# A change to a kernel

A Trainium2 kernel in Tile. Each change is traced through the code before it is run; then its result is given, and at the end why.

## The inputs

From the reference program:

~~~python
D_MODEL = 2048
BATCH = 1
SEQ = 256
DEPTH = 1
GDN_HEADS = 8
GDN_HEAD_DIM = 128
GDN_WIDTH = GDN_HEADS * GDN_HEAD_DIM
GDN_CONV = 4
GDN_CHUNK = 64
MOBA_HEADS = 8
MOBA_HEAD_DIM = 128
MOBA_WIDTH = MOBA_HEADS * MOBA_HEAD_DIM
MOBA_BLOCK = 256
MOBA_TOPK = 3
MOBA_QBLOCK = 64
ROPE_THETA = 500000.0
ROPE_DIM = MOBA_HEAD_DIM // 4
D_FF = 5632
FFN_CONV = 3
NORM_EPS = 1e-6
NEG_INF = -1e30
IN_SPLITS = (3 * GDN_WIDTH, GDN_HEADS, GDN_HEADS, GDN_WIDTH, 3 * MOBA_WIDTH, D_MODEL, D_MODEL)
IN_DIM = sum(IN_SPLITS)
kernel_name = "hybrid_gdn_moba_convffn"
_drawn_inputs = setup_inputs
def setup_inputs(seed: int = 0) -> dict:
    key = jax.random.key(seed)
    ks = jax.random.split(key, 20)
    f32 = jnp.float32
    L = DEPTH
    def nrm(k, shape, scale):
        return jax.random.normal(k, shape, f32) * scale
    x = nrm(ks[0], (BATCH, SEQ, D_MODEL), 1.0)
    positions = jnp.broadcast_to(jnp.arange(SEQ, dtype=jnp.int32), (BATCH, SEQ))
    ln1 = 1.0 + nrm(ks[1], (L, D_MODEL), 0.02)
    w_in = nrm(ks[2], (L, D_MODEL, IN_DIM), D_MODEL ** -0.5)
    gdn_conv = nrm(ks[3], (L, GDN_CONV, 3 * GDN_WIDTH), GDN_CONV ** -0.5)
    gdn_a_log = jnp.log(jax.random.uniform(ks[4], (L, GDN_HEADS), f32, 1.0, 16.0))
    dt = jnp.exp(jax.random.uniform(ks[5], (L, GDN_HEADS), f32, math.log(1e-3), math.log(1e-1)))
    gdn_dt_bias = dt + jnp.log(-jnp.expm1(-dt))
    gdn_norm = 1.0 + nrm(ks[6], (L, GDN_HEAD_DIM), 0.02)
    w_branch_a = nrm(ks[7], (L, GDN_WIDTH, D_MODEL), GDN_WIDTH ** -0.5)
    w_branch_b = nrm(ks[8], (L, MOBA_WIDTH, D_MODEL), MOBA_WIDTH ** -0.5)
    w_out = nrm(ks[9], (L, D_MODEL, D_MODEL), D_MODEL ** -0.5)
    ln2 = 1.0 + nrm(ks[10], (L, D_MODEL), 0.02)
    w_up = nrm(ks[11], (L, D_MODEL, 2 * D_FF), D_MODEL ** -0.5)
    ffn_conv = nrm(ks[12], (L, FFN_CONV, 2 * D_FF), FFN_CONV ** -0.5)
    ffn_conv_bias = nrm(ks[13], (L, 2 * D_FF), 0.01)
    w_down = nrm(ks[14], (L, D_FF, D_MODEL), D_FF ** -0.5)
    final_norm = 1.0 + nrm(ks[15], (D_MODEL,), 0.02)
    return {"x": x, "positions": positions, "ln1": ln1, "w_in": w_in, "gdn_conv": gdn_conv,
            "gdn_a_log": gdn_a_log, "gdn_dt_bias": gdn_dt_bias, "gdn_norm": gdn_norm,
            "w_branch_a": w_branch_a, "w_branch_b": w_branch_b, "w_out": w_out, "ln2": ln2,
            "w_up": w_up, "ffn_conv": ffn_conv, "ffn_conv_bias": ffn_conv_bias,
            "w_down": w_down, "final_norm": final_norm}
def setup_inputs(seed=0):
    import zlib
    import numpy as np
    out = dict(_drawn_inputs(seed))
    spreads = {}
    factors = {'ln1': 4.473, 'gdn_norm': 8.0, 'ln2': 13.867, 'ffn_conv_bias': 27.179, 'final_norm': 7.54}
    for name, (base, spread) in spreads.items():
        noise = np.random.default_rng([zlib.crc32(name.encode()), seed]).standard_normal(out[name].shape)
        drawn = base * np.exp(spread * noise) if base else spread * noise
        out[name] = jnp.asarray(drawn.astype(out[name].dtype))
    for name, factor in factors.items():
        out[name] = (out[name] * factor).astype(out[name].dtype)
    return out
~~~

## The kernel

This version passes the check below. Parts that the changes do not touch are left out, as marked.

~~~python
import math
from contextlib import ExitStack, nullcontext
from fractions import Fraction
import numpy as np
import concourse.bass as bass
import concourse.tile as tile
from concourse import mybir
from concourse._compat import with_exitstack
F32 = mybir.dt.float32
F32R = mybir.dt.float32r
I32 = mybir.dt.int32
AF = mybir.ActivationFunctionType
ALU = mybir.AluOpType
AX = mybir.AxisListType
PSUM = bass.MemoryType.PSUM
P = 128
T = 256
D = 2048
KD = D // P
H = 8
KB = H
DFF = 5632
NF = DFF // P
EPS = 1e-6
EVERY = 1700
ROOM = 2300
TABLE = 1220
ISSUE = 560
MORE = 11
LAND = 5200
TABLES = (AF.Exp, AF.Sigmoid, AF.Silu, AF.Sqrt, AF.Sin)
PLACE = {"v": 8}
TURN = 48
TURNED = (11,)
KICKS = {"gate": (7,), "br": (0,), "up": (1, 23)}
ATT_SCALE = 128 ** -0.5
CONST_FIELDS = [
    ("ident", 128), ("nm", 128), ("mb", 4 * 32), ("nm3", 3 * 128), ("invf", 1), ("rows", 160),
]
def const_array():
# ... lines 41 to 45 left out
    rows = np.zeros((16, 8, 2, 80))
# ... lines 47 to 54 left out
    return np.concatenate([c[n].reshape(P, -1) for n, _ in CONST_FIELDS], axis=1).astype(np.float32)
def pi_parts(scale, n):
    out = []
    two_pi = Fraction("6.283185307179586476925286766559005768394338798750211641949889")
    rest = two_pi * Fraction(scale)
    for i in range(n - 1):
        e = math.floor(math.log2(float(rest))) - 11
        q = Fraction(2) ** e
        part = (rest // q) * q
        out.append(float(part))
        rest -= part
    out.append(float(np.float32(float(rest))))
    return out
@with_exitstack
def layer_kernel(ctx: ExitStack, tc: tile.TileContext, w_first, xT, pos, cst, vec, convw, ffw, bdv,
                 w_gdn, w_bd, w_moba, w_mv, w_gate, w_ba, w_bb, w_o, w_up, w_dn, fnorm, out):
    nc = tc.nc
    pe, sp = nc.tensor, nc.sync
    class Metered:
        def __init__(self, eng, name, per, each):
            self.eng, self.name, self.per, self.each, self.table = eng, name, per, each, None
        def __getattr__(self, op):
            f = getattr(self.eng, op)
            def run(*args, **kw):
                n = max([a.free_size() for a in (*args, *kw.values()) if hasattr(a, "free_size")], default=0)
                if op == "reciprocal":
                    n *= 6
                if op == "dma_start":
                    n = ISSUE
                func = [a for a in (*args, *kw.values()) if isinstance(a, type(AF.Exp)) and a in TABLES]
                extra = TABLE if func and func[0] != self.table else 0
                self.table = func[0] if func else self.table
                met(self.name, n * self.per + self.each, extra)
                return f(*args, **kw)
            return run
    pool = Metered(nc.gpsimd, "pool", 1.0, 0)
    act, dve = Metered(nc.scalar, "act", 0.87, 110), Metered(nc.vector, "dve", 1.03, 60)
    keep = ctx.enter_context(tc.tile_pool(name="keep", bufs=1))
    wst = ExitStack()
    wpool = wst.enter_context(tc.tile_pool(name="wpool", bufs=2))
    def r3(t, b):
        return t.rearrange("p (a b) -> p a b", b=b)
    def mmg(ps, pairs, start=True, stop=True, **kw):
        n = len(pairs)
        for i, (a, b) in enumerate(pairs):
            pe.matmul(ps, a, b, start=(start and i == 0), stop=(stop and i == n - 1), **kw)
    quick, bg, load, clock, ready = [], [], {"dve": 0.0, "act": 0.0, "pool": 0.0}, [0.0], {}
    def met(name, n, more=0.0):
        load[name] += n + more
    def landed():
        return clock[0] + load["pool"] + LAND
    def step(jobs, it):
        old = dict(load)
        said = next(it, bg)
        if said is bg:
            jobs.remove(it)
        ready[id(it)] = clock[0] + max([load[e] for e in ("dve", "act") if load[e] > old[e]], default=0.0)
        if said == "land":
            ready[id(it)] = max(ready[id(it)], landed())
    def tick():
        clock[0] += EVERY
        for e in load:
            load[e] = max(load[e] - EVERY, 0.0)
        for jobs, most, soon_ in ((quick, ROOM + 1000, EVERY), (bg, ROOM, 0)):
            for it in list(jobs):
                if max(load["dve"], load["act"]) < most and ready.get(id(it), 0.0) <= clock[0] + soon_:
                    step(jobs, it)
    def flushed(jobs):
        while jobs:
            step(jobs, jobs[0])
    spent, mark = [0], [None]
    stream, made, gone, due, passed = [], [], set(), [0], [0]
    def pump():
        while len(made) < min(due[0], 2 * len(stream)):
            n, h = divmod(len(made), 2)
            if n > 1 and (n - 2, h) not in gone:
                return
            t = stream[n]
            if h == 0 and "raw" not in t:
                t["raw"] = fetch(t["src"])
            with tc.issue_after(t["after"]) if "after" in t else nullcontext():
                made.append(load_half(t["raw"], h, **t["how"]))
    taken = [0]
    def take():
        n = taken[0]
        taken[0] += 1
        due[0] = 2 * n + 4
        passed[0] = 0
        pump()
        return n, made[2 * n:2 * n + 2]
    def main_mm(ps, a, b, start, stop):
        mark[0] = pe.matmul(ps, a, b, start=start, stop=stop, skip_group_check=True).ins
        passed[0] += b.free_size()
        if passed[0] >= 6144:
            due[0] = 2 * taken[0] + 3
            pump()
        spent[0] += 215 if b.free_size() > T else 108
        if spent[0] >= EVERY:
            spent[0] = 0
            tick()
    def low(hi, lo, src, eng=None):
        return (eng or dve).tensor_tensor(lo, src, hi.bitcast(F32), op=ALU.subtract)
    def split(hi, lo, src):
        highs.append(act.copy(hi, src))
        return low(hi, lo, src)
    def three(ah, al, bh, bl):
        return [(ah, bh), (ah, bl), (al, bh)]
    lows, highs, again = [], [], []
    HALF = 1024
    def halves(at, into=None):
        return into or [wpool.tile([P, HALF + 64], F32R, name=t, tag=t, bufs=4)[:, at:at + HALF] for t in ("wh", "wl")]
    def fetch(src):
        raw = wpool.tile([P, 2048], F32, name="wraw", tag="wraw", bufs=3)
        sp.dma_start(raw, src)
        return raw
    def load_w(src, into=(None, None), piece=HALF, raw=None, at=0):
        raw = raw or fetch(src)
        return [load_half(raw, h, piece, at, into[h]) for h in range(2)]
    def load_half(raw, h, piece=HALF, at=0, into=None):
        wh, wl = halves(at, into)
        for o in range(0, HALF, piece):
            lows.append(split(wh[:, o:o + piece], wl[:, o:o + piece], raw[:, h * HALF + o:h * HALF + o + piece]))
        return wh, wl
    def cut(w, o, n):
        return [t[:, o % HALF:o % HALF + n] for t in w[o // HALF]]
    vc = keep.tile([P, 33], F32, name="vc")
    ln2v, gnv = vc[:, 16:32], vc[:, 32:33]
    ffv = keep.tile([P, 88, 4], F32, name="ffv")
    ones = keep.tile([P, P], F32, name="ones")
    pool.memset(ones, 1.0)
    epst = keep.tile([P, 1], F32, name="epst")
    act.activation(epst, ones[:, 0:1], AF.Identity, scale=EPS)
    pst = [None, None, None]
    class Parts:
        def __init__(self, pool, kt, name, turned=0, **kw):
            self.kt = kt
            self.flat = pool.tile([P, kt * 2 * T + turned * (64 + len(TURNED) * T)], F32R, name=name, **kw)
            self.all = self.flat[:, :kt * 2 * T].rearrange("p (k s t) -> p k s t", s=2, t=T)
        def one(self, k, a, turn=False):
            if turn and a and k in TURNED:
                o = self.kt * 2 * T + TURN + TURNED.index(k) * T
                return self.flat[:, o:o + T]
            return self.all[:, k, a, :]
        def two(self, k, a):
            return self.all[:, k:k + 2, a, :]
    def psum_pools(mm, sd):
        if pst[2]:
            pst[2].close()
        pst[2] = ExitStack()
        pst[0] = pst[2].enter_context(tc.tile_pool(name="ps_mm", bufs=mm, space=PSUM, reuse_waits="tile"))
        pst[1] = pst[2].enter_context(tc.tile_pool(name="ps_sd", bufs=sd, space=PSUM, reuse_waits="tile"))
    psum_pools(3, 5)
    def mmt(name):
        return pst[0].tile([P, 2, T], F32, name=name, tag="mm")
    def sdt(name):
        return pst[1].tile([P, 512], F32, name=name, tag="sd")
    def block(ps, j, nw, x, kt, k0=0, k1=None, turn=False):
        n, w = nw
        for k in range(k0, k1 or kt):
            o = (k + (j * kt if kt == H else 0)) * P
            wh, wl = cut(w, o, P)
            for w_, a in ((wh, 0), (wh, 1), (wl, 0)):
                main_mm(ps[:, j], w_, x.one(k, a, turn), j == k == a == 0 and w_ is wh,
                        k == kt - 1 and w_ is wl)
            if (o + P) % HALF == 0:
                gone.add((n, o // HALF))
    def chunk(x, kt, name, steps=((0, 0, None), (1, 0, None)), c=None):
        ps = mmt("ps_" + name)
# ... lines 223 to 235 left out
    def join(dst, ps, r):
        with tc.high_priority():
            dve.tensor_tensor(dst, ps, r, op=ALU.mult)
    def scaled(xv, lnv, k, x, eng=None):
        for j in range(xv.shape[1]):
            if eng is dve:
                dve.tensor_scalar(x.one(k + j, 0), xv[:, j, :], lnv[:, k + j:k + j + 1], None, op0=ALU.mult)
            else:
                act.activation(x.one(k + j, 0), xv[:, j, :], AF.Identity, scale=lnv[:, k + j:k + j + 1])
            dve.scalar_tensor_tensor(x.one(k + j, 1), xv[:, j, :], lnv[:, k + j:k + j + 1],
                                     x.one(k + j, 0).bitcast(F32), op0=ALU.mult, op1=ALU.subtract)
    def rstd(parts, tp, name, r=None):
        ps = sdt(name)[:, :T]
        mmg(ps, [(ones, t) for t in parts])
        r = r or tp.tile([P, T], F32, name=name)
        act.activation(r, ps, AF.Sqrt, bias=epst, scale=1.0 / D)
        dve.reciprocal(r, r)
        return r
    def both(r):
        return r[:, None, :].to_broadcast([P, 2, T])
    hst = ExitStack()
    hp = hst.enter_context(tc.tile_pool(name="hp", bufs=1, side="right"))
    hc = Parts(hp, KD, "hc", 1, tag="hc")
    gts = [keep.tile([P, 2, T], F32, name=f"gt{c}") for c in range(2)]
    front = ExitStack()
    fk = front.enter_context(tc.tile_pool(name="fk", bufs=1))
    n1 = ExitStack()
    g = n1.enter_context(tc.tile_pool(name="n1", bufs=1, side="right"))
    first = g.tile([P, 16 + KD * 6 * P], F32, name="first")
# ... lines 265 to 278 left out
    sq = [g.tile([P, 4, T], F32, name=f"sq1_{i}") for i in range(4)]
# ... lines 280 to 301 left out
    wbd = g.tile([P, KD, 16], F32, name="wbd")
    sp.dma_start(wbd, w_bd)
    bd = fk.tile([16, 2], F32, name="bd")
    sp.dma_start(bd, bdv)
    cwv = fk.tile([P, 24, 4], F32, name="cwv")
    sp.dma_start(cwv, convw)
    csize = sum(n for _, n in CONST_FIELDS)
    ct = fk.tile([P, csize], F32, name="ct")
    sp.dma_start(ct, cst)
    C, o = {}, 0
    for n, s in CONST_FIELDS:
        C[n] = ct[:, o:o + s]
# ... lines 314 to 331 left out
    R1 = fk.tile([P, T], F32, name="R1")
# ... lines 333 to 335 left out
    def pair(w, i):
        return [w[2 * i], w[2 * i + 1]]
    def tiles(srcs, **how):
        for t in srcs:
            stream.append({"src": t, "how": how})
    def values(gr):
        tiles([w_mv[2 * gr + q] for q in range(4)], at=PLACE["v"])
# ... lines 343 to 361 left out
    z0 = fk.tile([16, T], F32, name="z0")
# ... lines 363 to 365 left out
    ea = fk.tile([16, 1], F32, name="ea")
    gc = fk.tile([16, T], F32, name="gc")
    CS = fk.tile([P, 2, P], F32, name="CS")
    cols = fk.tile([P, 7, 16], F32, name="cols")
    n1.close()
    ya = fk.tile([P, H, T], F32, name="ya")
    yb = fk.tile([P, H, T], F32, name="yb")
    gl_st = ExitStack()
    dr = gl_st.enter_context(tc.tile_pool(name="dr", bufs=2, space=bass.MemoryType.DRAM))
    gl = gl_st.enter_context(tc.tile_pool(name="gl", bufs=2, reuse_waits="tile"))
    m_st = ExitStack()
    m = m_st.enter_context(tc.tile_pool(name="m", bufs=2, reuse_waits="tile"))
    gdn_st = ExitStack()
    g = gdn_st.enter_context(tc.tile_pool(name="g", bufs=2, side="right", reuse_waits="tile"))
    def rotary():
        while not left:
            yield
        posi = m.tile([P, 32], I32, name="posi", tag="pT_")
        pool.dma_start(posi, pos)
        yield "land"
        ang = m.tile([P, 32], F32, name="ang", tag="s_")
# ... lines 387 to 389 left out
        qn = m.tile([P, 32], F32, name="qn", tag="s_")
        MAGIC = 1.5 * 2 ** 23
        def turns(src, scale):
            with late():
                dve.tensor_scalar(qn, src, 1.0 / (2 * math.pi * scale), MAGIC, op0=ALU.mult, op1=ALU.add)
            dve.tensor_scalar(qn, qn, -MAGIC, None, op0=ALU.add)
        def less(dst, part):
            dve.scalar_tensor_tensor(dst, qn, -part, dst, op0=ALU.mult, op1=ALU.add)
        lo1 = m.tile([P, 32], F32, name="lo1", tag="pT_")
        lo2 = m.tile([P, 32], F32, name="lo2", tag="pT_")
# ... lines 400 to 426 left out
        cs = m.tile([P, 2, 32], F32, name="cs_", tag="s_")
# ... lines 428 to 439 left out
    def decay():
        nz, ez, den, sv, s2, pv, spv, gt = (m.tile([16, T], F32, name=n, tag=t) for n, t in (
            ("nz", "qk0"), ("ez", "qk0"), ("den", "qk1"), ("sv", "qk1"), ("s2", "s_"), ("pv", "s_"),
            ("spv", "pT_"), ("gt", "pT_")))
        for o in (32, 64, 96):
            dve.tensor_tensor(z0, z0, s[o:o + 16, :], op=ALU.add)
        yield
        dve.tensor_tensor(z0, z0, R1[:16, :], op=ALU.mult)
        zb = gc
        dve.tensor_scalar(zb, z0, bd[:, 0:1], None, op0=ALU.add)
        dve.scalar_tensor_tensor(nz, zb, -1.0, zb, op0=ALU.mult, op1=ALU.min)
        yield
        act.activation(ez, nz, AF.Exp)
        act.activation(ea, bd[:, 1:2], AF.Exp)
        yield
        act.activation(beta, z0, AF.Sigmoid)
        yield
        dve.tensor_scalar(den, ez, 2.0, None, op0=ALU.add)
        dve.reciprocal(den, den)
        yield
        dve.tensor_tensor(sv, ez, den, op=ALU.mult)
        dve.tensor_tensor(s2, sv, sv, op=ALU.mult)
        dve.tensor_scalar(pv, s2, 1.0 / 15, None, op0=ALU.mult)
        for n in (13, 11, 9, 7, 5, 3):
            if n in (13, 7):
                yield
            dve.scalar_tensor_tensor(pv, pv, 1.0 / n, s2, op0=ALU.add, op1=ALU.mult)
        yield
        dve.scalar_tensor_tensor(pv, pv, 1.0, sv, op0=ALU.add, op1=ALU.mult)
        dve.tensor_scalar(spv, zb, 0.0, None, op0=ALU.max)
        dve.scalar_tensor_tensor(spv, pv, 2.0, spv, op0=ALU.mult, op1=ALU.add)
        yield
        dve.tensor_scalar(gt, spv, ea, -1.0, op0=ALU.mult, op1=ALU.mult)
        for i in range(2):
            dve.tensor_tensor_scan(gc[:, i * P:(i + 1) * P], ones[:16, :], gt[:, i * P:(i + 1) * P], 0.0,
                                   op0=ALU.mult, op1=ALU.add)
        yield
        pool.dma_start(dG, gc)
        rem = m.tile([16, P], F32, name="rem", tag="qk0")
        dve.tensor_scalar(rem, gc[:, :P], gc[:, P - 1:P], -1.0, op0=ALU.subtract, op1=ALU.mult)
        yield "land"
        left.append(rem)
    pt_ = []
    def turned_in(rem):
        pt = sdt("pt_cols")
        pt_.append(pt)
        for i in range(2):
            pe.transpose(pt[:, i * 16:i * 16 + 16], gc[:, i * P:(i + 1) * P], ident[:16, :16])
            pe.transpose(pt[:, 48 + i * 16:64 + i * 16], beta[:, i * P:(i + 1) * P], ident[:16, :16])
        pe.transpose(pt[:, 32:48], rem, ident[:16, :16])
        for i in range(2):
            pe.transpose(pt[:, 80 + 16 * i:96 + 16 * i], R1[:16, i * P:(i + 1) * P], ident[:16, :16])
    def turned_out():
        pt = pt_.pop()
        dve.tensor_copy(cols.rearrange("p a b -> p (a b)"), pt[:, :112])
        dve.tensor_scalar(cols[:, 0:2, :].rearrange("p a b -> p (a b)"), pt[:, :32], -1.0, None, op0=ALU.mult)
    left, early, ended, joined, turned, seen, clear = [], [], [], [], [], [], []
    order_st = ExitStack()
    def conv_turns(t, ps, b0, to=None, now=True):
        def begin():
            un = g.tile([P, 2, T], F32, name="un", bufs=1)
            join(un, ps, R1b)
            return un
        if now:
            flushed(quick)
            un_ = begin()
        def turns():
            un = un_ if now else begin()
            joined.append(ps)
            yield
            for j in range(2):
                act.activation(t[:, j, :], un[:, j, :], AF.Identity, scale=cwv[:, b0 + j, 3:4])
            yield
            for j in range(2):
                w = cwv[:, b0 + j, :]
                for d in (1, 2, 3):
                    dve.scalar_tensor_tensor(t[:, j, d:], un[:, j, :T - d], w[:, 3 - d:4 - d], t[:, j, d:],
                                             op0=ALU.mult, op1=ALU.add)
                yield
            if to is None:
                act.activation(t, t, AF.Silu)
            else:
                act.activation(to, t.rearrange("p j (b c) -> p j b c", c=64), AF.Silu)
        return turns()
    def soon(f):
        def turns():
            yield
            f()
        quick.append(turns())
    dG = dr.tile([16, T], F32, name="dG", bufs=1)
    dS = dr.tile([2, 32, T], F32, name="dS", bufs=1)
    S1 = fk.tile([P, 2, P], F32, name="S1")
    S2 = fk.tile([P, 2, P], F32, name="S2")
    UB = fk.tile([P, 2, 2, P], F32, name="UB")
    for t in (S1, S2, UB):
        pool.memset(t, 0.0)
    def dram(t, offset, *ap):
        return bass.AP(tensor=t.tensor, offset=t.offset + offset, ap=[list(x) for x in ap])
    def wait(n):
        for _ in range(n):
            yield
    def late():
        return tc.issue_after(lows[-1].ins)
    def gdn(h0, kq, v):
        while h0 == 0 and (not left or convs[0]):
            yield
        gam = g.tile([P, 2, 3, P], F32, name="gam", bufs=1)
        pool.dma_start(gam[:, :, 0:2, :].rearrange("p j a b -> p j (a b)"), dram(dG, (8 + h0) * T, (0, P), (T, 2), (1, T)))
        sq = g.tile([P, 2, T], F32, name="sqq", bufs=1)
        act.activation(sq, kq[:, 1], AF.Square)
        yield
        kqh = g.tile([P, 2, 2, T], F32R, name="kqh", bufs=1)
        kql = g.tile([P, 2, 2, T], F32R, name="kql", bufs=1)
# ... lines 553 to 570 left out
        st = gl.tile([P, 8, 4], F32, name="st", bufs=3)
        jk = g.tile([P, P], F32, name="jk", bufs=1)
        pq = sdt("ssq")[:, :P]
        pe.transpose(pq, sq[:, 0, :P], ident)
        if left:
            turned_out()
            left.clear()
        dve.tensor_tensor(gam[:, :, 0::2, :], gam[:, :, 0:2, :], nm[:, None, None, :].to_broadcast([P, 2, 2, P]), op=ALU.add)
        def norms(i, d):
            for j in range(2):
                dve.scalar_tensor_tensor(jk, d[j], 1.0, ident, op0=ALU.mult, op1=ALU.mult,
                                         accum_out=st[:, 1, 2 * i + j:2 * i + j + 1])
# ... lines 583 to 588 left out
        dve.tensor_tensor(st[:, 3, :].rearrange("p (a b) -> p a b", b=2),
                          st[:, 3, :].rearrange("p (a b) -> p a b", b=2), cols[:, 3:5, h0:h0 + 2], op=ALU.mult)
        for j in range(2):
            c = 8 + h0 + j
            for q, a in enumerate((0, 2, 1)):
                act.activation(gam[:, j, q, :], gam[:, j, q, :], AF.Exp, bias=cols[:, a, c:c + 1])
        yield
        aq0 = gl.tile([P, 2, 2, T], F32, name="aq0")
        aq1 = gl.tile([P, 2, 2, P], F32, name="aq1")
        for j in range(2):
            gv = gam[:, j, 0:2, :].rearrange("p a b -> p (a b)")
            dve.scalar_tensor_tensor(aq0[:, j], p0[j], st[:, 3, j:j + 1], gv[:, None, :].to_broadcast([P, 2, T]),
                                     op0=ALU.mult, op1=ALU.mult)
        rt2 = gl.tile([P, 2, 2], F32, name="rt2")
# ... lines 603 to 616 left out
        vb = gl.tile([P, 2, 2, P], F32, name="vb")
        for i in range(2):
            for b in range(2):
                act.mul(vb[:, i, b], pvt[:, 2 * i + b], rt2[:, i, b:b + 1])
        dA = dr.tile([4, P + 1, P], F32, name="dA")
        pool.dma_start(dA[0:2, :P].rearrange("j s c -> s j c"), aq0[:, :, 0, :P])
        pool.dma_start(dA[2:4, :P].rearrange("j s c -> s j c"), aq1[:, :, 0, :])
        while 2 * len(early) < h0:
            yield
        X = gl.tile([P, 160], F32, name="X", bufs=1)
        pool.tensor_copy(X, C["rows"])
        yield "land"
        dC = dr.tile([16, 32, 32], F32, name="dC")
        for e in range(2):
            pool.dma_start(dC[8 * e:8 * e + 8], dram(dA, e * 32 * (P + 1), (64 * (P + 1), 8), (P, 32), (1, 32)))
        yield "land"
        Xa = gl.tile([P, 33 * 32], F32, name="Xa", bufs=1)
        pool.dma_start(Xa[:, :1024], dram(dC, 0, (1024, 16), (0, 8), (1, 1024)))
        yield "land"
        pool.memset(r3(Xa, 33)[:, :, 0:1], -1.0)
        yield
        Xd = X.rearrange("p (e x) -> p e x", e=2)[:, :, :64].rearrange(
            "p e (r c) -> p e r c", c=32)
        Ad = Xa.rearrange("p (e x) -> p e x", e=2)[:, :, :512].rearrange("p e (m c) -> p e m c", c=32)
        for i in range(1, 16):
            tm = gl.tile([P, 2, 2, 16], F32, name="tm", tag="tm", bufs=1)
# ... lines 643 to 648 left out
        dX = dr.tile([16, 256], F32, name="dX")
        pool.dma_start(dX.rearrange("q (a r c) -> (q a) r c", r=2, c=16), X1)
        yield
        while 2 * len(seen) < h0:
            yield
        for q in range(4):
            pool.dma_start(S1[32 * q:32 * q + 32, :, 32 * q:32 * q + 32],
                           dram(dA, q * 64 * (P + 1) + 32, (P, 32), (2 * (P + 1) * P, 2), (1, 32)))
        def rows(dst, w, a, neg):
            tm = gl.tile([P, 2, 16, 16], F32, name="tw", tag="tm", bufs=1)
            dve.tensor_tensor(tm, w[:, :, None, :].to_broadcast([P, 2, 16, 16]),
                              a.rearrange("p m c -> p c m")[:, None].to_broadcast([P, 2, 16, 16]), op=ALU.mult)
            dve.tensor_reduce(dst, tm, axis=AX.X, op=ALU.add, negate=neg)
        W = gl.tile([P, 2, 16], F32, name="W", bufs=1)
        rows(W, X0, r3(Xa[:, :512], 32)[:, :, 16:], True)
        yield "land"
        Xr = gl.tile([P, 16, 16], F32, name="Xr", bufs=1)
# ... lines 666 to 669 left out
        dE = dr.tile([16, 32, 32], F32, name="dE")
        for e in range(2):
            pool.dma_start(dram(dE, 512 * e, (1024, 16), (64, 8), (1, 64)), X[:, 64 * e:64 * e + 64])
        early.append(h0)
        yield "land"
        E = gl.tile([P, 2, 2, 32], F32, name="E", bufs=1)
        while 2 * len(ended) < h0:
            yield
        pool.dma_start(E.rearrange("p e i c -> p (e i) c"), dram(dE, 0, (32, P), (4096, 4), (1, 32)))
        for j in range(2):
            pool.dma_start(S2[64 * j:64 * j + 64, :, 64 * j:64 * j + 64],
                           dram(dA, j * (P + 1) * P + 64, (P, 64), (2 * (P + 1) * P, 2), (1, 64)))
        yield "land"
        Et = gl.tile([P, 2, 32], F32, name="Et", bufs=1)
        dve.transpose(Et, E[:, 0])
        for b in range(2):
            for q in range(4):
                pool.dma_start(UB[32 * q:32 * q + 32, :, b, 32 * q:32 * q + 32],
                               dram(dE, q % 2 * 8192 + q // 2 * 2048 + b * 1024, (32, 32), (4096, 2), (1, 32)))
            yield
        there = landed()
        py = r3(sdt("py")[:, :64], 32)
        for i in range(2):
            pe.matmul(py[:, i], S1[:, i], Et[:, i], start=True, stop=True)
        yield
        seen.append(h0)
        Y = gl.tile([P, 2, 4, 32], F32, name="Y", bufs=1)
        dve.tensor_tensor(Y, py[:, :, None, :].to_broadcast([P, 2, 4, 32]),
                          r3(C["mb"], 32)[:, None].to_broadcast([P, 2, 4, 32]), op=ALU.mult)
# ... lines 699 to 710 left out
        u = gl.tile([P, 4, P], F32, name="u", bufs=1)
        def apart(i, b, pw):
            for j in range(2):
                act.copy(u[64 * b:64 * b + 64, 2 * i + j, :], pw[64 * j:64 * j + 64, :])
        for i in range(2):
# ... lines 716 to 718 left out
            w0 = gl.tile([P, P], F32, name="w0", bufs=1)
            act.copy(w0, p0_)
            apart(i, 0, p0_)
            yield
            pz = sdt("z0")[:, :P]
            pe.matmul(pz, S2[:, i], w0, start=True, stop=True)
            yield
            dve.tensor_tensor(vb[:, i, 1], vb[:, i, 1], pz, op=ALU.subtract)
            yield
            p1_ = sdt("w1")[:, :P]
            pe.matmul(p1_, UB[:, i, 1], vb[:, i, 1], start=True, stop=True)
            yield
            apart(i, 1, p1_)
            yield
            if i == 0:
# ... lines 734 to 738 left out
                    for b in range(2):
                        o = slice(64 * j, 64 * j + 64)
                        dve.tensor_tensor(vb[o, 1, b], vb[o, 1, b], pr[64 * b:64 * b + 64, j, :], op=ALU.subtract)
                yield
        ended.append(h0)
        po = r3(sdt("po"), P)
        for j in range(2):
# ... lines 746 to 748 left out
        ot = gl.tile([P, 4, P], F32, name="ot", bufs=1)
# ... lines 750 to 757 left out
        yield
        for p in range(4):
            act.mul(ot[:, p], po[:, p], st[:, 7, p:p + 1])
        yield
        pot = r3(sdt("pot"), T)
        for i in range(2):
            for j in range(2):
                pe.transpose(pot[:, j, i * P:(i + 1) * P], ot[:, 2 * i + j, :], ident)
        yield
        yv = ya[:, h0:h0 + 2, :]
        dve.scalar_tensor_tensor(yv, pot, gnv, yv, op0=ALU.mult, op1=ALU.mult)
    def moba(h0, q, k, v):
        X_ = m.tile([P, 2, P], F32, name="X_", bufs=1)
        Xc = m.tile([P, 2, P], F32, name="Xc", bufs=1)
        Xs = m.tile([P, 2, P], F32, name="Xs", bufs=1)
        def each(f):
            for a, t in enumerate((q, k)):
                for b in range(2):
                    f(t[16 * b:16 * b + 16].rearrange("p j t -> p (j t)"), b, slice(64 * a, 64 * a + 64))
# ... lines 777 to 794 left out
        def largest(j):
            s_ = m.tile([P, 3 * P], F32, name="s_")
            mx = m.tile([P, 4], F32, name="mx")
            dve.tensor_tensor(s_, pss[j][:, :3 * P], C["nm3"], op=ALU.add)
            dve.tensor_reduce(mx[:, 0:1], s_[:, :T], axis=AX.X, op=ALU.max)
            dve.tensor_reduce(mx[:, 1:2], s_[:, T:], axis=AX.X, op=ALU.max)
            dve.tensor_scalar(mx[:, 0:2], mx[:, 0:2], -ATT_SCALE, None, op0=ALU.mult)
            ss.append(s_)
            mxs.append(mx)
        def exps(j):
            s_, mx = ss[j], mxs[j]
            act.activation(s_[:, :T], s_[:, :T], AF.Exp, bias=mx[:, 0:1], scale=ATT_SCALE, accum_out=mx[:, 2:3])
            act.activation(s_[:, T:], s_[:, T:], AF.Exp, bias=mx[:, 1:2], scale=ATT_SCALE, accum_out=mx[:, 3:4])
        def share(j):
            s_, mx = ss[j], mxs[j]
            dve.reciprocal(mx[:, 2:4], mx[:, 2:4])
            dve.tensor_scalar(s_[:, :T], s_[:, :T], mx[:, 2:3], None, op0=ALU.mult)
            dve.tensor_scalar(s_[:, T:], s_[:, T:], mx[:, 3:4], None, op0=ALU.mult)
# ... lines 813 to 819 left out
        share(0)
        yield
        share(1)
        yield
        pps = []
        for j in range(2):
            s_ = ss[j]
# ... lines 827 to 832 left out
        for j in range(2):
            pT = m.tile([P, 3 * P], F32, name="pT_")
# ... lines 835 to 837 left out
        py = r3(sdt("py_b"), T)
# ... lines 839 to 847 left out
    def need(n):
        while len(joined) < n:
            step(quick, quick[0])
    def delta(gr):
        h0 = 2 * gr
        kq = g.tile([P, 2, 2, T], F32, name="kq", bufs=1)
        v = g.tile([P, 4, 2 * 64], F32, name="v", bufs=1)
        vt = g.tile([P, 2, T], F32, name="vt", bufs=1)
        vd = v.rearrange("p b (j c) -> p j b c", c=64)
        if gr == 0:
            order_st.enter_context(tc.manual_schedule(engines={
                mybir.EngineType.DVE, mybir.EngineType.Activation, mybir.EngineType.Pool,
                mybir.EngineType.PE}))
            load.update(dve=2400.0, act=0.0, pool=0.0)
            bg.append(decay())
            def first_convs():
                yield from conv_turns(kq[:, 1], ps_q0, h0, now=False)
                yield from conv_turns(kq[:, 0], ps_k0, 8 + h0, now=False)
                while not pv_:
                    yield
                yield from conv_turns(vt, pv_[0], 16 + h0, vd, now=False)
                convs.clear()
                convs.append(False)
            pv_ = []
# ... lines 872 to 886 left out
    def queries(gr):
        qk = []
        for a in range(2):
            if gr == 0:
                need(2 + a)
            ps = chunk(hc, KD, "moba")
            t = m.tile([P, 2, T], F32, name=f"qk{a}")
            join(t, ps, R1b)
            qk.append(t)
        return qk
    def values_of():
        ps = [mmt("ps_v").rearrange("p a b -> p (a b)") for _ in range(2)]
        for q_ in range(4):
            n, w = take()
            for h in range(2):
                for i in range(2):
                    s = slice(i * P, (i + 1) * P)
                    for k in range(2 * h, 2 * h + 2):
                        a = q_ * 4 + k
                        wh, wl = cut(w, k * 512, 512)
                        main_mm(ps[i], hc.one(a, 0)[:, s], wh, a == 0, False)
                        main_mm(ps[i], hc.one(a, 0)[:, s], wl, False, False)
                        main_mm(ps[i], hc.one(a, 1)[:, s], wh, False, a == KD - 1)
                gone.add((n, h))
        v4 = m.tile([P, 2, 2 * T], F32, name="v_")
        for i in range(2):
            act.mul(v4[:, i, :], ps[i], cols[:, 5 + i, 0:1])
        return v4
    def attend(gr, qk, v4):
        bg.append(moba(2 * gr, *qk, v4[:, :, (gr % 2) * T:(gr % 2 + 1) * T]))
    delta(0)
    qk = queries(0)
    v4 = values_of()
    attend(0, qk, v4)
    delta(1)
    attend(1, queries(1), v4)
# ... lines 923 to 925 left out
    v4 = values_of()
    attend(2, qk, v4)
    attend(3, queries(3), v4)
    def gate(c, t):
        join(t, chunk(hc, KD, "gate", c=c), R1b)
        soon(lambda: act.activation(t, t, AF.Sigmoid))
# ... lines 932 to 937 left out
    gp = y_st.enter_context(tc.tile_pool(name="gp", bufs=1, side="right", reuse_waits="tile"))
    more = gp.tile([P, MORE, 2, T], F32, name="gts")
# ... lines 940 to 946 left out
    gq = y_st.enter_context(tc.tile_pool(name="gq", bufs=1, side="right", reuse_waits="tile"))
    last = gq.tile([P, 14 - MORE, 2, T], F32, name="gtl")
    gts += [last[:, c] for c in range(14 - MORE)]
    for c in range(2 + MORE, 16):
        gate(c, gts[c])
    flushed(quick)
    order_st.close()
    yp = y_st.enter_context(tc.tile_pool(name="yp", bufs=1, side="right", reuse_waits="tile"))
    yc = []
    for t, nm_ in ((ya, "a"), (yb, "b")):
        yc.append(Parts(yp, H, "yc" + nm_))
        for i in range(4):
            s = slice(2 * i, 2 * i + 2)
            act.copy(yc[-1].two(2 * i, 0), t[:, s])
            low(yc[-1].two(2 * i, 0), yc[-1].two(2 * i, 1), t[:, s], pool)
    front.close()
    m_st = ExitStack()
    m = m_st.enter_context(tc.tile_pool(name="mp", bufs=1, reuse_waits="tile"))
    m.tile([P, 8], F32, name="before_mc")
    mc = Parts(m, KD, "mc")
    for c in range(8):
        bts = [yp.tile([P, 2, T], F32, name="bt", bufs=3) for _ in range(2)]
        join(bts[0], chunk(yc[0], H, "br", c=2 * c), gts[c])
        ps = chunk(yc[1], H, "br")
# ... lines 971 to 982 left out
    bkeep = bk.enter_context(tc.tile_pool(name="bkeep", bufs=1, side="right", reuse_waits="tile"))
    bp = ExitStack()
    b = bp.enter_context(tc.tile_pool(name="b", bufs=2, reuse_waits="tile"))
    xst = ExitStack()
    xp = xst.enter_context(tc.tile_pool(name="xp", bufs=1, side="right", reuse_waits="tile"))
    xt = xp.tile([P, 8, KD, 32], F32, name="xt")
    R2 = bkeep.tile([P, T], F32, name="R2")
    sqa = b.tile([P, 2, T], F32, name="sqa", bufs=1)
    h2 = Parts(hp, KD, "h2", 1, tag="hc")
    for c in range(8):
        steps = ((0, 0, KD - 2), (1, 0, 8), (0, KD - 2, KD), (1, 8, KD))
        ps = chunk(mc, KD, "wo", c=c, **({} if c else dict(steps=steps)))
        if c % 2 == 0:
            xb = b.tile([P, 4, T], F32, name="xb")
            sp.dma_start(xb, xT[:, 2 * c:2 * c + 4, :])
        xc = xb[:, c % 2 * 2:c % 2 * 2 + 2]
        dve.tensor_tensor(xc, xc, ps, op=ALU.add)
# ... lines 1000 to 1002 left out
        else:
            sq = b.tile([P, 2, T], F32, name="sq2")
# ... lines 1005 to 1014 left out
    b = bk.enter_context(tc.tile_pool(name="b2", bufs=2, reuse_waits="tile"))
    xn = b.tile([P, 2, 4, KD, 32], F32, name="xn", bufs=1)
# ... lines 1017 to 1021 left out
    ak = bk.enter_context(tc.tile_pool(name="ak", bufs=1, side="right", reuse_waits="tile"))
    acts = ak.tile([P, NF, T], F32, name="acts")
    for c in range(NF):
        ps = chunk(h2, KD, "up", c=c)
        un = b.tile([P, 2, T], F32, name="unf")
        join(un, ps, R2b)
        t = b.tile([P, 2, T], F32, name="cvf")
# ... lines 1029 to 1034 left out
        sg = b.tile([P, T], F32, name="sg")
        act.activation(sg, t[:, 0, :], AF.Silu)
        pool.tensor_tensor(acts[:, c, :], sg, t[:, 1, :], op=ALU.mult)
    fw = ak.tile([P, D], F32, name="fw")
    act.dma_start(fw, fnorm.to_broadcast([P, D]))
    pst[2].close()
    ps_d = ctx.enter_context(tc.tile_pool(name="ps_d", bufs=1, space=PSUM, reuse_waits="tile"))
    pd = [[ps_d.tile([P, 512], F32, name=f"pd{i}_{n}") for n in range(4)] for i in range(2)]
    order = [(1, 2), (1, 3)] + [(0, n) for n in range(4)] + [(1, 0), (1, 1)]
    def residual(i, n):
        t = pd[i][n].rearrange("p (k r d) -> p k r d", r=4, d=32)
        dve.tensor_tensor(t, t, xn[:, i, :, 4 * n:4 * n + 4].rearrange("p r k d -> p k r d"), op=ALU.add)
    LAST = 4
    wl = {}
    tail = Parts(hp, KD, "tail", 1, tag="hc").flat[:, :8192].rearrange("p (t k n) -> p t k n", t=2, k=2)
    def down(i, n, k, stop=False, o=0, w_=512):
        ah, al, w = wl[k]
        s = slice(i * P, (i + 1) * P)
        mmg(pd[i][n][:, o:o + w_], three(ah[:, s], al[:, s], *cut(w, n * 512 + o, w_)), start=(k == 0), stop=stop,
            skip_group_check=True)
    for k in range(NF):
        last = k >= NF - LAST
        ab = LAST if last else 2
        ah = b.tile([P, T], F32R, name="ah", tag="ah" + "L" * last, bufs=ab)
        al = b.tile([P, T], F32R, name="al", tag="al" + "L" * last, bufs=ab)
# ... lines 1060 to 1062 left out
        wl[k] = (ah, al, load_w(w_dn[k], into))
# ... lines 1064 to 1069 left out
    for i in range(2):
        sm = b.tile([P, 8], F32, name="sm")
        ots = []
        pieces = [(n, 0, 512) for n in range(4)]
        for q, (n, o, w_) in enumerate(pieces):
            for k in range(NF - LAST, NF):
                down(i, n, k, k == NF - 1, o, w_)
            if o == 0:
                scr = b.tile([P, 512], F32, name="scr")
                ots.append(b.tile([P, 512], F32, name="ot_", bufs=5))
# ... lines 1080 to 1099 left out
def blocks(w, cw=P):
    k, n = w.shape
    return w.reshape(k // P, P, n // cw, cw).transpose(2, 1, 0, 3).reshape(n // cw, P, k // P * cw)
def kernel(x, positions, ln1, w_in, gdn_conv, gdn_a_log, gdn_dt_bias, gdn_norm, w_branch_a, w_branch_b,
           w_out, ln2, w_up, ffn_conv, ffn_conv_bias, w_down, final_norm):
    import concourse.bacc as bacc
    from concourse.bass_utils import run_bass_kernel_spmd
    def cols(v):
        return np.asarray(v).reshape(-1, P).T
    def by_group(*ws):
        n = ws[0].shape[0] // 2
        return np.stack([w.reshape(n, 2, P, -1) for w in ws], axis=1).reshape(2 * n * len(ws), P, -1)
    def by_pair(w):
        return w.reshape(-1, 2, P, w.shape[2]).transpose(0, 2, 1, 3).reshape(w.shape[0] // 2, P, -1)
    x, w_in = np.asarray(x), np.asarray(w_in)[0]
    W = H * P
# ... lines 1116 to 1125 left out
    arrays = {
        "first": np.concatenate([ln1c, first], axis=1),
        "xT": xT,
        "pos": np.tile(np.asarray(positions).reshape(8, 32), (16, 1)),
# ... lines 1130 to 1134 left out
        "bdv": np.stack([np.tile(np.asarray(gdn_dt_bias)[0], 2), np.tile(np.asarray(gdn_a_log)[0], 2)], axis=1),
# ... lines 1136 to 1149 left out
    for name, a in arrays.items():
        a = np.ascontiguousarray(a)
        ins[f"in_{name}"] = a
        args.append(nc.dram_tensor(f"in_{name}", a.shape, mybir.dt.from_np(a.dtype), kind="ExternalInput").ap())
    args.append(nc.dram_tensor("out_0", (T, D), F32, kind="ExternalOutput").ap())
# ... lines 1155 to 1159 left out
~~~

## The check

Each version is built for the chip and then run in the instruction-level simulator with its race detector on. The run must end, and the outputs must be finite and agree with the reference within bounds. A version can fail by a data race, a semaphore race, a deadlock, NaN or inf, wrong values, a read of memory that it has not written, or a refusal by the build. The simulator fills memory that was never written with NaN and refuses most reads of bytes that still belong to an earlier tile. Tile gives a tile its slot at its first write; tiles of one tag take their slots in the order in which the code first writes them, while other ready work may be reordered; a deadlock over slots is found when the kernel is built. The race detector takes semaphore waits and drains, with what follows from them, as order. Queue order serves between TensorE's matmuls and transposes, except in the row-tile case below; on another engine it does not order a compute instruction's write after an earlier compute instruction's read, whatever the distance. It also counts as data races, when nothing orders them, two engines on one PSUM bank and 32-partition quadrant, reads included; two matmuls from different row tiles of one tiling mode into one bank and quadrant; and two Pool instructions in which different Q7 cores both read or both write the same 16 partitions, the cores being counted from each operand's start partition. A wait on an engine's compute instruction covers its earlier compute instructions. Most reads of SBUF or PSUM bytes last written under another tensor's name are refused, padding included.

## Change 1, to the kernel above

~~~diff
--- before.py
+++ after.py
@@ -23,11 +23,13 @@
 NF = DFF // P
 EPS = 1e-6
 EVERY = 1700
-ROOM = 2300
+ROOM = 3300
 TABLE = 1220
 ISSUE = 560
-MORE = 11
-LAND = 5200
+MORE = 12
+WAIT = 2
+W1 = 1
+LAND = 4700
 TABLES = (AF.Exp, AF.Sigmoid, AF.Silu, AF.Sqrt, AF.Sin)
 PLACE = {"v": 8}
 TURN = 48
@@ -71,8 +73,8 @@
     nc = tc.nc
     pe, sp = nc.tensor, nc.sync
     class Metered:
-        def __init__(self, eng, name, per, each):
-            self.eng, self.name, self.per, self.each, self.table = eng, name, per, each, None
+        def __init__(self, eng, name, per, each, least=0):
+            self.eng, self.name, self.per, self.each, self.least, self.table = eng, name, per, each, least, None
         def __getattr__(self, op):
             f = getattr(self.eng, op)
             def run(*args, **kw):
@@ -84,11 +86,11 @@
                 func = [a for a in (*args, *kw.values()) if isinstance(a, type(AF.Exp)) and a in TABLES]
                 extra = TABLE if func and func[0] != self.table else 0
                 self.table = func[0] if func else self.table
-                met(self.name, n * self.per + self.each, extra)
+                met(self.name, max(n * self.per + self.each, self.least), extra)
                 return f(*args, **kw)
             return run
     pool = Metered(nc.gpsimd, "pool", 1.0, 0)
-    act, dve = Metered(nc.scalar, "act", 0.87, 110), Metered(nc.vector, "dve", 1.03, 60)
+    act, dve = Metered(nc.scalar, "act", 0.87, 110), Metered(nc.vector, "dve", 1.03, 60, 200)
     keep = ctx.enter_context(tc.tile_pool(name="keep", bufs=1))
     wst = ExitStack()
     wpool = wst.enter_context(tc.tile_pool(name="wpool", bufs=2))
@@ -115,6 +117,8 @@
         clock[0] += EVERY
         for e in load:
             load[e] = max(load[e] - EVERY, 0.0)
+        while behind and behind[0][0] <= clock[0]:
+            behind.pop(0)[1]()
         for jobs, most, soon_ in ((quick, ROOM + 1000, EVERY), (bg, ROOM, 0)):
             for it in list(jobs):
                 if max(load["dve"], load["act"]) < most and ready.get(id(it), 0.0) <= clock[0] + soon_:
@@ -141,6 +145,8 @@
         due[0] = 2 * n + 4
         passed[0] = 0
         pump()
+        while len(behind) > max(len(made) - 2 * n - 2, 0):
+            behind.pop(0)[1]()
         return n, made[2 * n:2 * n + 2]
     def main_mm(ps, a, b, start, stop):
         mark[0] = pe.matmul(ps, a, b, start=start, stop=stop, skip_group_check=True).ins
@@ -159,7 +165,7 @@
         return low(hi, lo, src)
     def three(ah, al, bh, bl):
         return [(ah, bh), (ah, bl), (al, bh)]
-    lows, highs, again = [], [], []
+    lows, highs, again, stated, behind = [], [], [], [], []
     HALF = 1024
     def halves(at, into=None):
         return into or [wpool.tile([P, HALF + 64], F32R, name=t, tag=t, bufs=4)[:, at:at + HALF] for t in ("wh", "wl")]
@@ -173,7 +179,12 @@
     def load_half(raw, h, piece=HALF, at=0, into=None):
         wh, wl = halves(at, into)
         for o in range(0, HALF, piece):
-            lows.append(split(wh[:, o:o + piece], wl[:, o:o + piece], raw[:, h * HALF + o:h * HALF + o + piece]))
+            hi, lo, src = wh[:, o:o + piece], wl[:, o:o + piece], raw[:, h * HALF + o:h * HALF + o + piece]
+            if not stated:
+                lows.append(split(hi, lo, src))
+                continue
+            highs.append(act.copy(hi, src))
+            behind.append((clock[0] + load["act"], lambda hi=hi, lo=lo, src=src: lows.append(low(hi, lo, src))))
         return wh, wl
     def cut(w, o, n):
         return [t[:, o % HALF:o % HALF + n] for t in w[o // HALF]]
@@ -493,7 +504,7 @@
         pt = pt_.pop()
         dve.tensor_copy(cols.rearrange("p a b -> p (a b)"), pt[:, :112])
         dve.tensor_scalar(cols[:, 0:2, :].rearrange("p a b -> p (a b)"), pt[:, :32], -1.0, None, op0=ALU.mult)
-    left, early, ended, joined, turned, seen, clear = [], [], [], [], [], [], []
+    left, early, ended, joined, turned, clear, whole = [], [], [], [], [], [], []
     order_st = ExitStack()
     def conv_turns(t, ps, b0, to=None, now=True):
         def begin():
@@ -593,6 +604,8 @@
             for q, a in enumerate((0, 2, 1)):
                 act.activation(gam[:, j, q, :], gam[:, j, q, :], AF.Exp, bias=cols[:, a, c:c + 1])
         yield
+        while 2 * len(whole) < h0 - 2:
+            yield
         aq0 = gl.tile([P, 2, 2, T], F32, name="aq0")
         aq1 = gl.tile([P, 2, 2, P], F32, name="aq1")
         for j in range(2):
@@ -621,17 +634,17 @@
         dA = dr.tile([4, P + 1, P], F32, name="dA")
         pool.dma_start(dA[0:2, :P].rearrange("j s c -> s j c"), aq0[:, :, 0, :P])
         pool.dma_start(dA[2:4, :P].rearrange("j s c -> s j c"), aq1[:, :, 0, :])
-        while 2 * len(early) < h0:
-            yield
-        X = gl.tile([P, 160], F32, name="X", bufs=1)
-        pool.tensor_copy(X, C["rows"])
         yield "land"
         dC = dr.tile([16, 32, 32], F32, name="dC")
         for e in range(2):
             pool.dma_start(dC[8 * e:8 * e + 8], dram(dA, e * 32 * (P + 1), (64 * (P + 1), 8), (P, 32), (1, 32)))
         yield "land"
+        while 2 * len(early) < h0:
+            yield
         Xa = gl.tile([P, 33 * 32], F32, name="Xa", bufs=1)
         pool.dma_start(Xa[:, :1024], dram(dC, 0, (1024, 16), (0, 8), (1, 1024)))
+        X = gl.tile([P, 160], F32, name="X", bufs=1)
+        pool.tensor_copy(X, C["rows"])
         yield "land"
         pool.memset(r3(Xa, 33)[:, :, 0:1], -1.0)
         yield
@@ -649,11 +662,6 @@
         dX = dr.tile([16, 256], F32, name="dX")
         pool.dma_start(dX.rearrange("q (a r c) -> (q a) r c", r=2, c=16), X1)
         yield
-        while 2 * len(seen) < h0:
-            yield
-        for q in range(4):
-            pool.dma_start(S1[32 * q:32 * q + 32, :, 32 * q:32 * q + 32],
-                           dram(dA, q * 64 * (P + 1) + 32, (P, 32), (2 * (P + 1) * P, 2), (1, 32)))
         def rows(dst, w, a, neg):
             tm = gl.tile([P, 2, 16, 16], F32, name="tw", tag="tm", bufs=1)
             dve.tensor_tensor(tm, w[:, :, None, :].to_broadcast([P, 2, 16, 16]),
@@ -676,6 +684,9 @@
         while 2 * len(ended) < h0:
             yield
         pool.dma_start(E.rearrange("p e i c -> p (e i) c"), dram(dE, 0, (32, P), (4096, 4), (1, 32)))
+        for q in range(4):
+            pool.dma_start(S1[32 * q:32 * q + 32, :, 32 * q:32 * q + 32],
+                           dram(dA, q * 64 * (P + 1) + 32, (P, 32), (2 * (P + 1) * P, 2), (1, 32)))
         for j in range(2):
             pool.dma_start(S2[64 * j:64 * j + 64, :, 64 * j:64 * j + 64],
                            dram(dA, j * (P + 1) * P + 64, (P, 64), (2 * (P + 1) * P, 2), (1, 64)))
@@ -692,7 +703,6 @@
         for i in range(2):
             pe.matmul(py[:, i], S1[:, i], Et[:, i], start=True, stop=True)
         yield
-        seen.append(h0)
         Y = gl.tile([P, 2, 4, 32], F32, name="Y", bufs=1)
         dve.tensor_tensor(Y, py[:, :, None, :].to_broadcast([P, 2, 4, 32]),
                           r3(C["mb"], 32)[:, None].to_broadcast([P, 2, 4, 32]), op=ALU.mult)
@@ -724,7 +734,7 @@
             pe.matmul(pz, S2[:, i], w0, start=True, stop=True)
             yield
             dve.tensor_tensor(vb[:, i, 1], vb[:, i, 1], pz, op=ALU.subtract)
-            yield
+            yield from wait(W1)
             p1_ = sdt("w1")[:, :P]
             pe.matmul(p1_, UB[:, i, 1], vb[:, i, 1], start=True, stop=True)
             yield
@@ -739,7 +749,7 @@
                     for b in range(2):
                         o = slice(64 * j, 64 * j + 64)
                         dve.tensor_tensor(vb[o, 1, b], vb[o, 1, b], pr[64 * b:64 * b + 64, j, :], op=ALU.subtract)
-                yield
+                yield from wait(W1)
         ended.append(h0)
         po = r3(sdt("po"), P)
         for j in range(2):
@@ -758,7 +768,7 @@
         yield
         for p in range(4):
             act.mul(ot[:, p], po[:, p], st[:, 7, p:p + 1])
-        yield
+        yield from wait(2)
         pot = r3(sdt("pot"), T)
         for i in range(2):
             for j in range(2):
@@ -766,6 +776,7 @@
         yield
         yv = ya[:, h0:h0 + 2, :]
         dve.scalar_tensor_tensor(yv, pot, gnv, yv, op0=ALU.mult, op1=ALU.mult)
+        whole.append(h0)
     def moba(h0, q, k, v):
         X_ = m.tile([P, 2, P], F32, name="X_", bufs=1)
         Xc = m.tile([P, 2, P], F32, name="Xc", bufs=1)
@@ -820,7 +831,7 @@
         share(0)
         yield
         share(1)
-        yield
+        yield from wait(WAIT)
         pps = []
         for j in range(2):
             s_ = ss[j]
@@ -859,6 +870,7 @@
                 mybir.EngineType.DVE, mybir.EngineType.Activation, mybir.EngineType.Pool,
                 mybir.EngineType.PE}))
             load.update(dve=2400.0, act=0.0, pool=0.0)
+            stated.append(True)
             bg.append(decay())
             def first_convs():
                 yield from conv_turns(kq[:, 1], ps_q0, h0, now=False)
@@ -950,6 +962,9 @@
     for c in range(2 + MORE, 16):
         gate(c, gts[c])
     flushed(quick)
+    while behind:
+        behind.pop(0)[1]()
+    stated.clear()
     order_st.close()
     yp = y_st.enter_context(tc.tile_pool(name="yp", bufs=1, side="right", reuse_waits="tile"))
     yc = []
~~~

### Trace

1. Hunks in diff order.
- Constants: `ROOM` 3300, `MORE` 12 (sizes `more` in `gp`, `last` in `gq`), `LAND` 4700, new `WAIT = 2`, `W1 = 1`.
- `Metered`: a floor of 200 in the dve estimate; host arithmetic only.
- `tick`, `take`: emit entries of `behind`.
- `load_half`: under `stated`, the dve write of `wl` (reads `wraw`, `wh`) is deferred.
- Lists: `seen` out; `whole`, `stated`, `behind` in.
- `gdn`: a `whole` gate before `aq0`; the `early` gate and the `X` copy move behind `dC`; the `S1` fill moves behind the `ended` gate; `wait(W1)`, `wait(2)`; `whole.append`.
- `moba`: `wait(WAIT)` after `share(1)`.
- `delta(0)` sets `stated`; the region's end drains `behind` and clears `stated`.

2. Dependencies follow the order in which instructions are traced, so the first question is whether a matmul can be traced on `wl` before its deferred write. Each half adds one entry to `made` and, with `piece=HALF`, one entry to `behind`, in the same order. `take` drains to `len(made) - 2*n - 2`. Example n=10: `due` = 24, and `pump` makes halves up to 23 if `(9,0)` and `(9,1)` are in `gone`. The limit is 24−22 = 2, so only halves 22 and 23 may remain, and 20 and 21 are written before the return. With `len(made)` = 22 the limit is 0. At the last stream tile `len(made) = 2*len(stream)` gives 0 as well. The drain loop closes this. A `how` carrying a smaller `piece` would only drain more, since the entries kept are the newest.

3. The `pump` inside `main_mm` sets `due = 2*taken+3`. During tile 10, `taken` = 11, `due` = 25, and half 24 = (12,0) is made once `(10,0)` is gone. It is read only after `take` with n=12, which drains it. Both ends of the region hold: before `stated`, `behind` is empty, and the final `while behind` writes the prefetched `br` halves before `stated.clear()`. `load_w` for `w_dn` then takes the `split` path.

4. `wl` slots, 4 per tag: does deferral reorder first writes? `behind` is first-in first-out, so `wl` tiles are first written in half order. The write of half 24 needs the slot of half 20, whose readers were all traced when `(10,0)` entered `gone`; tracing the write later only adds distance. A deferred dve write therefore waits on PE work traced earlier, and no cycle forms.

5. `wraw` slots, 3: can a fetch take a slot whose deferred reader is untraced? `fetch` for tile 12 happens at half 24, needing the slot of tile 9. Halves 18 and 19 were drained at `take` n=9. Tiles 10, 11 and 12 are the three live ones. The release of a raw tile depends on all its accessors, the late `low` included. Prefetches stored as `t["raw"]` are set in `pump`.

6. `late()` uses `lows[-1].ins`. `lows` now grows only when a `low` is traced, so the edge points at an instruction already traced and cannot point forward. `lows` is non-empty if halves were loaded before `delta(0)`; `ps_q0` implies such loads, in lines left out. The deferred `low` also falls outside `tc.issue_after(t["after"])`, which is a NoSync edge only, while the read of `hi` stays a tracked dependency. Uses of `again` and `KICKS` lie in `chunk`, which is partly left out.

7. `S1` is one tile shared by all four `gdn` calls; is the loss of `seen` safe? Group h0=2 now fills `S1` after `while 2 * len(ended) < h0`, meaning group 0 has passed `ended.append`, which follows `pe.matmul(py[:, i], S1[:, i], ...)`. For h0=6, three entries are needed and they arrive in group order. The new gate is stricter than the old one. The fill is traced before this group's own `py` matmul, and it writes only the 32×32 diagonal blocks over the zeros of the memset. Source extent: the largest offset is 3·64·129+32 + 31·128 + 33024 + 31 = 61823, below 4·129·128 = 66048.

8. `dA` (bufs=2) is now read later. Group 0's reads end at the `S1`/`S2` fills, where `S2` already read it. Group 4 writes its `dA` after the gate `2*len(whole) < h0-2`, which needs group 0 complete. The same gate protects the two-slot tiles `aq0`, `aq1`, `rt2` and `vb`: under the stated engine order, no third allocation is traced while both slots have untraced readers. `st` has 3 slots and is taken before that gate; h0=6 needs group 0's slot. Group 6 starts in a `delta(3)` whose one-slot `kq` follows group 4's use; whether group 0 is finished by then depends on tick timing and on lines 872–886.

9. `X` and `Xa`, one slot each: group 2 now first writes them after `early` holds group 0. `early.append` follows the `dE` stores from `X` and the `rows` reads of `Xa`; lines 666–669 also precede it. The `X` copy still precedes `yield "land"` and the loop over `Xd`. Within this job its Pool neighbours are the `Xa` DMA before it and the memset of `Xa` after it. The Trainium skill, "GPSIMD Engine Reference", states that consecutive Pool instructions are no barrier between cores. Here the copy touches `X` and `ct`, the memset touches `Xa`, and all start at partition 0 with 128 partitions, so each core keeps its own 16.

10. Can the gates spin at trace time? `flushed` steps `jobs[0]` only, the oldest job. Every gate waits on an older `gdn`, which sits earlier in `bg`, so the head always advances.

11. PSUM tag `sd`, 5 slots, with longer holds. `W1 = 1` equals the old single yield. `wait(2)` comes after `act.mul` has read `po` and before `pot` is taken, so it holds no bank. `wait(WAIT)` follows the `exps`, when `pss` has already been read by `largest`; it lengthens the hold on SBUF tiles, `s_` among them. A larger `ROOM` lets more jobs step per tick, so two `gdn` calls, one `moba` and `pt_cols` may overlap differently. The peak count cannot be formed without lines 553–570 and 777–847.

12. Space. One gate tile is 2·256·4 = 2048 bytes per partition. `more` grows from 22528 to 24576 bytes and `last` shrinks from 6144 to 4096; the count stays 2+12+2 = 16, with `range(14, 16)` covering `last`. The sum at `gq` is unchanged, but `gp` opens earlier, while other pools may still be open (lines 932–946 left out), so that moment gains 2048 bytes. The total cannot be formed from the printed lines.

13. Weighing. No printed line yields a certain fault. Possible faults, in the order met: a refusal for space from step 12, then a build-time slot deadlock from the new interleaving in steps 8 and 11; both rest on unseen lines. The riskiest new access is the matmul read of `wl` after its deferred write, closed by `while len(behind) > max(len(made) - 2 * n - 2, 0)` in `take`. The forecast is a pass.

Verdict before the run: it passes the check (chance of passing: 66 in 100).

### Result

The version read memory that it had not written, or went out of bounds.

~~~text
RuntimeError: Attempt to read data for sbuf tensor cols_423 (id: 43) accessed memory that's uninitialized
~~~

## Trying a fix

The message says that some read of `cols` met bytes never written. Only `turned_out` writes it in the printed code, all 112 columns, inside the first `gdn` job and behind `if left:`. The later `cols` reads in that job follow the write. `values_of` does not: the main path traces `act.mul(v4[:, i, :], ps[i], cols[:, 5 + i, 0:1])` after its matmuls, whatever step that job has reached. Only the estimates in `tick` kept the write first. The change moves those estimates: the dve floor of 200 prices a 32-column operation at 200 instead of about 93, and `ROOM = 3300` admits a larger backlog, which pushes `ready` later. These two likely set it off, since left-out lines fix the exact count. The repair must hold the read until `turned_out` is traced. A gate at the read does this for any constants.

~~~diff
--- before.py
+++ after.py
@@ -505,5 +505,6 @@
         dve.tensor_copy(cols.rearrange("p a b -> p (a b)"), pt[:, :112])
         dve.tensor_scalar(cols[:, 0:2, :].rearrange("p a b -> p (a b)"), pt[:, :32], -1.0, None, op0=ALU.mult)
-    left, early, ended, joined, turned, clear, whole = [], [], [], [], [], [], []
+        shown.append(True)
+    left, early, ended, joined, turned, clear, whole, shown = [], [], [], [], [], [], [], []
     order_st = ExitStack()
     def conv_turns(t, ps, b0, to=None, now=True):
@@ -921,4 +922,6 @@
                         main_mm(ps[i], hc.one(a, 1)[:, s], wh, False, a == KD - 1)
                 gone.add((n, h))
+        while not shown:
+            tick()
         v4 = m.tile([P, 2, 2 * T], F32, name="v_")
         for i in range(2):
~~~

The added `tick` calls step `decay`, the convolutions and the first `gdn` job by the usual rules until `turned_out` has been traced, so `act.mul` then has a write to depend on. No tile is added. The loop would spin if that job were not yet in `bg`, or if it waited on something that only the main path supplies; lines 872 to 886 decide this. A similar timing assumption about `CS`, or a slot deadlock, may have been hidden. A pass is likelier than not. Chance of passing: 66 in 100.

The patched version passed the check.

The run bears out the missing gate between `turned_out` and the `act.mul` of `values_of`; the patched version was not run on a chip. It does not show which estimate tipped the pacing; on that point the try rested partly on left-out lines. The patch cures the fault and keeps the change. The loop holds back the main path's later tracing and moves `clock[0]` on without matmuls of `main_mm`.

## Why change 1 failed

The rule comes from the code and the message: the dependencies of a tile follow the order of tracing, so a read traced before the first write waits on nothing. In the passing kernel only tick counting placed the write before the end of the first `values_of()`.

One shift in that pacing goes beyond the estimates already named: the deferred `low` adds its dve load inside `tick`, after the decrement and before the jobs are tested, or at the drain in `take`. Which of the shifts tips the order was not run.

A chip would be harmed too. ScalarE would have no wait on the VectorE write; the Trainium skill's "Trainium Architecture — The Big Picture" says that engines synchronize only through semaphores. `v4` could be scaled by stale bytes.

The trace in hindsight. No step visited `cols` or the end of `values_of`. Step 1 dismissed the meter as "a floor of 200 in the dve estimate; host arithmetic only", although `step` and `tick` use `load` and `ready` to decide when each job's instructions are traced. Step 11 saw that "A larger `ROOM` lets more jobs step per tick" but followed it only to PSUM slots. No step asked whether every main-line read of a background product has a gate: before its `act.mul`, `values_of` has no `need`, `flushed` or list test. The chain's exact length involves omitted lines, but the place that lacks the gate is printed. Step 10's "Every gate waits on an older `gdn`" is too wide: the first `gdn` waits on `left` and `convs`, `rotary` waits on `left`, and `first_convs` waits on `pv_`. It holds for the gates that the change adds or moves.

Step 13's "No printed line yields a certain fault" ranked space and slot deadlock first; neither occurred, and the patched version touches neither `MORE` nor the gates of steps 7 to 10. Its "riskiest new access", the matmul read of `wl`, was sound; the faulty read is an old access whose place in the trace order moved. The counts of steps 2, 7 (61823, 66048) and 12 recount correctly.

To carry over. When a change alters the constants or cost estimates that pace generator jobs at trace time, list each tile that a background job writes and straight-line code reads, and find the explicit gate that places the write first. A read with no such gate held only by tick counts.
